# Final-norm gain tiles: when the last layer's closing routine allocates and loads them from shared slots

A Trainium2 kernel in Tile, reviewed for correctness before it was run.

## The reference

~~~python
import jax, jax.numpy as jnp
from jax import lax
import numpy as np
D_MODEL = 2048
BATCH = 1
SEQ = 256
DEPTH = 2
MLA_HEADS = 8
MLA_Q_LORA = 512
MLA_KV_LORA = 512
MLA_NOPE = 128
MLA_ROPE = 64
MLA_V = 128
MLA_QK = MLA_NOPE + MLA_ROPE
MLSTM_HEADS = 4
MLSTM_DK = 128
MLSTM_DV = 256
MLSTM_CHUNK = 128
CONV_WIDTH = 4
FORGET_BIAS = 3.0
DIL_HEADS = 16
DIL_HEAD_DIM = 128
DIL_PATTERNS = ((128, 1), (512, 4), (2048, 16))
DIL_BLOCK = 128
Q_BLOCK = 128
D_FF = 4 * D_MODEL
ROPE_THETA = 10000.0
NORM_EPS = 1e-6
N_EVEN = (DEPTH + 1) // 2
N_ODD = DEPTH // 2
EVEN_SPLIT_SIZES = (MLA_Q_LORA, MLA_KV_LORA, MLA_ROPE, 2 * MLSTM_HEADS * MLSTM_DK,
                    MLSTM_HEADS * MLSTM_DV, MLSTM_HEADS, MLSTM_HEADS, MLSTM_HEADS * MLSTM_DV)
EVEN_IN = sum(EVEN_SPLIT_SIZES)
EVEN_MIX = MLA_HEADS * MLA_V + MLSTM_HEADS * MLSTM_DV
ODD_MIX = DIL_HEADS * DIL_HEAD_DIM
kernel_name = 'hybrid_mla_mlstm_dilated_trunk'
def rms_norm(x, g):
    x32 = x.astype(jnp.float32)
    y = x32 * lax.rsqrt(jnp.mean(x32 * x32, axis=-1, keepdims=True) + NORM_EPS)
    return (y * g.astype(jnp.float32)).astype(x.dtype)
def rope(x, pos):
    d = x.shape[-1]
    half = d // 2
    inv = ROPE_THETA ** (-jnp.arange(half, dtype=jnp.float32) * 2.0 / d)
    ang = pos.astype(jnp.float32)[:, None] * inv[None, :]
    cos, sin = jnp.cos(ang), jnp.sin(ang)
    x32 = x.astype(jnp.float32)
    x1, x2 = x32[..., :half], x32[..., half:]
    return jnp.concatenate([x1 * cos - x2 * sin, x1 * sin + x2 * cos], axis=-1).astype(x.dtype)
def causal_attention(q, k, v, scale):
    B, H, S, dq = q.shape
    dv = v.shape[-1]
    nb = S // Q_BLOCK
    qb = q.reshape(B, H, nb, Q_BLOCK, dq).transpose(2, 0, 1, 3, 4)
    kpos = jnp.arange(S)
    def one_block(args):
        q_blk, i = args
        s = jnp.einsum('bhqd,bhkd->bhqk', q_blk, k).astype(jnp.float32) * scale
        qpos = i * Q_BLOCK + jnp.arange(Q_BLOCK)
        s = jnp.where(kpos[None, :] <= qpos[:, None], s, -jnp.inf)
        p = jax.nn.softmax(s, axis=-1)
        return jnp.einsum('bhqk,bhkd->bhqd', p.astype(v.dtype), v)
    out = lax.map(one_block, (qb, jnp.arange(nb)))
    return out.transpose(1, 2, 0, 3, 4).reshape(B, H, S, dv)
def causal_depthwise_conv(x, w, b):
    C = x.shape[-1]
    y = lax.conv_general_dilated(x, w[:, None, :], window_strides=(1,),
                                 padding=((CONV_WIDTH - 1, 0),),
                                 dimension_numbers=('NWC', 'WIO', 'NWC'),
                                 feature_group_count=C)
    return y + b
def mlstm_chunkwise(q, k, v, ig, lf):
    B, H, S, dk = q.shape
    dv = v.shape[-1]
    L = MLSTM_CHUNK
    nc = S // L
    def chunks(t):
        return jnp.moveaxis(t.reshape((B, H, nc, L) + t.shape[3:]), 2, 0)
    xs = (chunks(q), chunks(k), chunks(v), chunks(ig), chunks(lf))
    tril = jnp.tril(jnp.ones((L, L), dtype=bool))
    def step(carry, inp):
        C, n, m_prev = carry
        qc, kc, vc, ic, fc = inp
        b = jnp.cumsum(fc, axis=-1)
        D = b[..., :, None] - b[..., None, :] + ic[..., None, :]
        D = jnp.where(tril, D, -jnp.inf)
        m_inter = b + m_prev[..., None]
        m_row = jnp.maximum(m_inter, jnp.max(D, axis=-1))
        W = jnp.exp(D - m_row[..., None]) * jnp.einsum('bhtd,bhsd->bhts', qc, kc)
        inter = jnp.exp(m_inter - m_row)
        num = jnp.einsum('bhts,bhsv->bhtv', W, vc) + inter[..., None] * jnp.einsum('bhtd,bhdv->bhtv', qc, C)
        den = jnp.sum(W, axis=-1) + inter * jnp.einsum('bhtd,bhd->bht', qc, n)
        h = num / jnp.maximum(jnp.abs(den), jnp.exp(-m_row))[..., None]
        bL = b[..., -1]
        g = bL[..., None] - b + ic
        m_new = jnp.maximum(bL + m_prev, jnp.max(g, axis=-1))
        wk = jnp.exp(g - m_new[..., None])
        decay = jnp.exp(bL + m_prev - m_new)
        C_new = decay[..., None, None] * C + jnp.einsum('bhsd,bhsv->bhdv', kc * wk[..., None], vc)
        n_new = decay[..., None] * n + jnp.einsum('bhs,bhsd->bhd', wk, kc)
        return (C_new, n_new, m_new), h
    init = (jnp.zeros((B, H, dk, dv), jnp.float32), jnp.zeros((B, H, dk), jnp.float32),
            jnp.zeros((B, H), jnp.float32))
    _, h = lax.scan(step, init, xs)
    return jnp.moveaxis(h, 0, 2).reshape(B, H, S, dv)
def even_mixer(h, pos, w_in, q_norm, w_uq, kv_norm, w_ukv, conv_w, conv_b, b_i, b_f, w_out):
    B, S, _ = h.shape
    proj = h @ w_in
    cuts = np.cumsum(EVEN_SPLIT_SIZES)[:-1].tolist()
    c_q, c_kv, k_r, m_qk, m_v, m_i, m_f, m_o = jnp.split(proj, cuts, axis=-1)
    q = (rms_norm(c_q, q_norm) @ w_uq).reshape(B, S, MLA_HEADS, MLA_QK).transpose(0, 2, 1, 3)
    q = jnp.concatenate([q[..., :MLA_NOPE], rope(q[..., MLA_NOPE:], pos)], axis=-1)
    kv = (rms_norm(c_kv, kv_norm) @ w_ukv).reshape(B, S, MLA_HEADS, MLA_NOPE + MLA_V).transpose(0, 2, 1, 3)
    k_nope, v = kv[..., :MLA_NOPE], kv[..., MLA_NOPE:]
    k_rope = rope(k_r, pos)[:, None]
    k = jnp.concatenate([k_nope, jnp.broadcast_to(k_rope, (B, MLA_HEADS, S, MLA_ROPE))], axis=-1)
    a_out = causal_attention(q, k, v, MLA_QK ** -0.5)
    a_out = a_out.transpose(0, 2, 1, 3).reshape(B, S, MLA_HEADS * MLA_V)
    qk = jax.nn.silu(causal_depthwise_conv(m_qk, conv_w, conv_b))
    mq, mk = jnp.split(qk, 2, axis=-1)
    heads = lambda t, e: t.reshape(B, S, MLSTM_HEADS, e).transpose(0, 2, 1, 3).astype(jnp.float32)
    mq = heads(mq, MLSTM_DK)
    mk = heads(mk, MLSTM_DK) * (MLSTM_DK ** -0.5)
    mv = heads(m_v, MLSTM_DV)
    ig = (m_i + b_i).astype(jnp.float32).transpose(0, 2, 1)
    lf = jax.nn.log_sigmoid((m_f + b_f).astype(jnp.float32)).transpose(0, 2, 1)
    hm = mlstm_chunkwise(mq, mk, mv, ig, lf)
    hm = hm.transpose(0, 2, 1, 3).reshape(B, S, MLSTM_HEADS * MLSTM_DV)
    hm = (jax.nn.sigmoid(m_o.astype(jnp.float32)) * hm).astype(h.dtype)
    return jnp.concatenate([a_out, hm], axis=-1) @ w_out
def dilated_branch(q, k, v, window, dilation):
    B, H, S, dh = q.shape
    span = window // dilation
    L = S // dilation
    nb = -(-L // DIL_BLOCK)
    Lp = nb * DIL_BLOCK
    def residues(t):
        t = t.reshape(B, H, L, dilation, dh).transpose(0, 1, 3, 2, 4)
        t = jnp.pad(t, ((0, 0), (0, 0), (0, 0), (0, Lp - L), (0, 0)))
        return t.reshape(B, H, dilation, nb, DIL_BLOCK, dh)
    def band(t):
        prev = jnp.pad(t, ((0, 0), (0, 0), (0, 0), (1, 0), (0, 0), (0, 0)))[:, :, :, :nb]
        return jnp.concatenate([prev, t], axis=4)
    qb = residues(q)
    kw, vw = band(residues(k)), band(residues(v))
    s = jnp.einsum('bhrnqd,bhrnkd->bhrnqk', qb, kw).astype(jnp.float32) * (dh ** -0.5)
    qi = jnp.arange(DIL_BLOCK)[:, None]
    kj = jnp.arange(2 * DIL_BLOCK)[None, :]
    dist = DIL_BLOCK + qi - kj
    key_sub = (jnp.arange(nb)[:, None, None] - 1) * DIL_BLOCK + kj[None]
    mask = (dist >= 0) & (dist <= span) & (key_sub >= 0)
    s = jnp.where(mask, s, -jnp.inf)
    m = jnp.max(s, axis=-1, keepdims=True)
    p = jnp.exp(s - m)
    den = jnp.sum(p, axis=-1)
    o = jnp.einsum('bhrnqk,bhrnkd->bhrnqd', p.astype(vw.dtype), vw).astype(jnp.float32) / den[..., None]
    lse = m[..., 0] + jnp.log(den)
    def merge(t):
        e = t.shape[-1]
        t = t.reshape(B, H, dilation, Lp, e)[:, :, :, :L]
        return t.transpose(0, 1, 3, 2, 4).reshape(B, H, S, e)
    return merge(o), merge(lse[..., None])[..., 0]
def odd_mixer(h, pos, w_qkv, w_out):
    B, S, _ = h.shape
    qkv = (h @ w_qkv).reshape(B, S, 3, DIL_HEADS, DIL_HEAD_DIM).transpose(2, 0, 3, 1, 4)
    q, k, v = rope(qkv[0], pos), rope(qkv[1], pos), qkv[2]
    outs, lses = [], []
    for window, dilation in DIL_PATTERNS:
        o_g, lse_g = dilated_branch(q, k, v, window, dilation)
        outs.append(o_g)
        lses.append(lse_g)
    alpha = jax.nn.softmax(jnp.stack(lses), axis=0)
    o = jnp.einsum('gbhs,gbhsd->bhsd', alpha, jnp.stack(outs))
    o = o.transpose(0, 2, 1, 3).reshape(B, S, ODD_MIX).astype(h.dtype)
    return o @ w_out
def squared_relu_mlp(h, w1, w2):
    return jnp.square(jax.nn.relu(h @ w1)) @ w2
def setup_inputs(seed: int = 0) -> dict:
    key = jax.random.key(seed)
    ks = jax.random.split(key, 18)
    f32 = jnp.float32
    res = (2 * DEPTH) ** -0.5
    def dense(k, shape, fan_in, gain=1.0):
        return jax.random.normal(k, shape, f32) * (gain * fan_in ** -0.5)
    def norm_gain(k, shape):
        return 1.0 + 0.05 * jax.random.normal(k, shape, f32)
    return {
        'x': jax.random.normal(ks[0], (BATCH, SEQ, D_MODEL), f32),
        'norm_mix': norm_gain(ks[1], (DEPTH, D_MODEL)),
        'norm_mlp': norm_gain(ks[2], (DEPTH, D_MODEL)),
        'ev_w_in': dense(ks[3], (N_EVEN, D_MODEL, EVEN_IN), D_MODEL),
        'mla_q_norm': norm_gain(ks[4], (N_EVEN, MLA_Q_LORA)),
        'mla_w_uq': dense(ks[5], (N_EVEN, MLA_Q_LORA, MLA_HEADS * MLA_QK), MLA_Q_LORA),
        'mla_kv_norm': norm_gain(ks[6], (N_EVEN, MLA_KV_LORA)),
        'mla_w_ukv': dense(ks[7], (N_EVEN, MLA_KV_LORA, MLA_HEADS * (MLA_NOPE + MLA_V)), MLA_KV_LORA),
        'mlstm_conv_w': dense(ks[8], (N_EVEN, CONV_WIDTH, 2 * MLSTM_HEADS * MLSTM_DK), CONV_WIDTH),
        'mlstm_conv_b': 0.01 * jax.random.normal(ks[9], (N_EVEN, 2 * MLSTM_HEADS * MLSTM_DK), f32),
        'mlstm_b_i': 0.1 * jax.random.normal(ks[10], (N_EVEN, MLSTM_HEADS), f32),
        'mlstm_b_f': FORGET_BIAS + 0.1 * jax.random.normal(ks[11], (N_EVEN, MLSTM_HEADS), f32),
        'ev_w_out': dense(ks[12], (N_EVEN, EVEN_MIX, D_MODEL), EVEN_MIX, res),
        'od_w_qkv': dense(ks[13], (N_ODD, D_MODEL, 3 * ODD_MIX), D_MODEL),
        'od_w_out': dense(ks[14], (N_ODD, ODD_MIX, D_MODEL), ODD_MIX, res),
        'mlp_w1': dense(ks[15], (DEPTH, D_MODEL, D_FF), D_MODEL),
        'mlp_w2': dense(ks[16], (DEPTH, D_FF, D_MODEL), D_FF, res),
        'norm_final': norm_gain(ks[17], (D_MODEL,)),
    }
def reference(x, norm_mix, norm_mlp, ev_w_in, mla_q_norm, mla_w_uq, mla_kv_norm, mla_w_ukv,
              mlstm_conv_w, mlstm_conv_b, mlstm_b_i, mlstm_b_f, ev_w_out, od_w_qkv, od_w_out,
              mlp_w1, mlp_w2, norm_final):
    pos = jnp.arange(x.shape[1])
    for layer in range(DEPTH):
        i = layer // 2
        h = rms_norm(x, norm_mix[layer])
        if layer % 2 == 0:
            mix = even_mixer(h, pos, ev_w_in[i], mla_q_norm[i], mla_w_uq[i], mla_kv_norm[i],
                             mla_w_ukv[i], mlstm_conv_w[i], mlstm_conv_b[i], mlstm_b_i[i],
                             mlstm_b_f[i], ev_w_out[i])
        else:
            mix = odd_mixer(h, pos, od_w_qkv[i], od_w_out[i])
        x = x + mix
        x = x + squared_relu_mlp(rms_norm(x, norm_mlp[layer]), mlp_w1[layer], mlp_w2[layer])
    return rms_norm(x, norm_final)
_drawn_inputs = setup_inputs
def setup_inputs(seed=0):
    import zlib
    import numpy as np
    out = dict(_drawn_inputs(seed))
    spreads = {}
    factors = {'norm_mix': 4.209,
     'mla_q_norm': 8.0,
     'mla_kv_norm': 8.0,
     'mlstm_conv_b': 200.0,
     'mlstm_b_i': 24.712,
     'mlstm_b_f': 64.0}
    for name, (base, spread) in spreads.items():
        noise = np.random.default_rng([zlib.crc32(name.encode()), seed]).standard_normal(out[name].shape)
        drawn = base * np.exp(spread * noise) if base else spread * noise
        out[name] = __import__('jax').numpy.asarray(drawn.astype(out[name].dtype))
    for name, factor in factors.items():
        out[name] = (out[name] * factor).astype(out[name].dtype)
    return out
~~~

## The kernel before

This version deadlocked:

~~~text
DeadlockException: Deadlock detected!
Tile yp_19944 (needed by I-19946, InstActivation from kernel.py::883) is waiting for a slot of tag 'bt' of pool 'mlp1' (bufs=2); all of that tag's slots are held by gf1_19714, gf2_19716.
Tile z_20093 (needed by I-20094, InstMatmult from kernel.py::115) is waiting for a slot of tag 'mis' of pool 'pmis' (bufs=4); all of that tag's slots are held by ym1_19724, ym5_19725, ym6_19727, ym7_19726.
If the tiles on a line above must be live at the same time, raise bufs= for their tag or give some of them another tag.
  line 993, in kernel: nc, feeds = build(inputs)
  line 984, in build: with tile.TileContext(nc) as tc:
~~~

Parts that the change does not touch are left out, as marked.

~~~python
from contextlib import ExitStack
import numpy as np
import concourse.bass as bass
import concourse.tile as tile
from concourse import mybir
from concourse._compat import with_exitstack
F32 = mybir.dt.float32
FR = mybir.dt.float32r
AF = mybir.ActivationFunctionType
OP = mybir.AluOpType
P = 128
S = 256
NB = 2
D = 2048
KD = D // P
FF = 8192
NQ = 4
SEVEN = 7
EPS = 1e-6
BIG = -3.0e38
MLA_SCALE = 192 ** -0.5
DIL_SCALE = 128 ** -0.5
ML_SCALE = 128 ** -0.5
THETA = 10000.0
# ... lines 25 to 55 left out
def trunk(ctx: ExitStack, tc: tile.TileContext, plan, a, c_first, c_even, c_odd, out):
    nc = tc.nc
    const = ctx.enter_context(tc.tile_pool(name="const", bufs=1))
    xpool = ctx.enter_context(tc.tile_pool(name="xpool", bufs=1))
    tpool = ctx.enter_context(tc.tile_pool(name="tpool", bufs=1))
    wpool = ctx.enter_context(tc.tile_pool(name="wpool", bufs=1))
    pacc = ctx.enter_context(tc.tile_pool(name="pacc", bufs=1, space=bass.MemoryType.PSUM))
    pmis = ctx.enter_context(tc.tile_pool(name="pmis", bufs=4, space=bass.MemoryType.PSUM))
    n_t = [0]
    def t_tile():
        n_t[0] += 1
        return tpool.tile([P, 2, S], FR, name=f"T{n_t[0]}", tag="T", bufs=16)
    mpool = [None]
    def m_tile():
        n_t[0] += 1
        return mpool[0].tile([P, 2, S], FR, name=f"M{n_t[0]}", tag="M", bufs=17)
    n_a = [0]
    def acc(name, bank=None):
# ... lines 74 to 76 left out
        return pacc.tile([P, 512], F32, name=name, tag=f"acc{bank}", bufs=1)
    def mis(name):
        return pmis.tile([P, 512], F32, name=name, tag="mis")
# ... lines 80 to 86 left out
    def load(w, blocks, shape, pool=wpool, tag="raw", bufs=4):
        name, layer, row = w
        stream, tiles = plan[name, layer]
        at = sum(m for t in tiles for _, _, m in t) * P
        tiles.append([(row + k * P, c, m) for k, c, m in blocks])
        kt, n = shape
        n_w[0] += 1
        raw = pool.tile([P, kt, n], F32, name=f"wr{n_w[0]}", tag=tag, bufs=bufs)
        nc.sync.dma_start(raw, stream[at:at + P * kt * n].rearrange("(p k n) -> p k n", k=kt, n=n))
        return raw
    def halves(raw, pool=None, tag="", bufs=4):
        n_w[0] += 1
        hi = (pool or wpool).tile(list(raw.shape), FR, name=f"wh{n_w[0]}", tag=f"hi{tag}", bufs=bufs)
        lo = (pool or wpool).tile(list(raw.shape), FR, name=f"wl{n_w[0]}", tag=f"lo{tag}", bufs=bufs)
# ... lines 101 to 127 left out
    def steps_tokens(Ts, w, c0, n, evac, kt=2, order=None, name="a", split_first=False):
# ... lines 129 to 133 left out
        def make(gi, g):
            def go():
                if gi == 0:
                    box["a"] = [acc(f"{name}{b}") for b in range(NB)]
                hi, lo = weights(w, g[0], len(g), c0, n)
                for j, k in enumerate(g):
                    mm_tokens(box["a"], n, Ts[k], hi[:, j, :], lo[:, j, :],
                              gi == 0 and j == 0, gi == len(groups) - 1 and j == len(g) - 1)
                if gi == len(groups) - 1:
                    evac(box["a"])
            return go
        return [make(gi, g) for gi, g in enumerate(groups)]
    def steps_seven(pool, H, pairs, w, c, early, late, name="y", hold=()):
        box = {}
        rest = [k for k in range(len(H) // 2) if k not in pairs and k not in hold]
        def seven(k):
# ... lines 150 to 155 left out
            def go_a():
# ... lines 157 to 162 left out
                ta = pool.tile([P, 2, 512], F32, name=f"ta{n_w[0]}", tag="ta", bufs=1)
                tb = pool.tile([P, 2, 512], F32, name=f"tb{n_w[0]}", tag="tb", bufs=1)
# ... lines 165 to 174 left out
            def go_b():
                if first:
                    box["c"] = {i: acc(f"{name}c{i[0]}{i[1]}", n) for n, i in enumerate(((1, 0), (0, 1), (0, 0)))}
                m, cc = box["m"], box["c"]
                product(m[6], 6, *t[2], 0, last)
# ... lines 180 to 184 left out
            return [go_a, go_b]
        def eight(k, j):
            def go():
                cc = box["c"]
# ... lines 189 to 198 left out
            return go
        return [seven(k) for k in pairs], [[eight(k, j) for j in range(2)] for k in rest]
    def steps_feats(Ts, w, c0, evac, n=256, name="f", kt=4, bank=None):
        box = {}
        groups = [range(i, i + kt) for i in range(0, len(Ts), kt)]
        def make(gi, g):
# ... lines 205 to 212 left out
            return go
        return [make(gi, g) for gi, g in enumerate(groups)]
    def both(pool, out, ac, name):
        t = pool.tile([P, S], F32, name=f"bt_{name}", tag="bt", bufs=2)
        nc.scalar.activation(t, ac[:, S:], AF.Copy)
        nc.vector.tensor_add(out, ac[:, :S], t)
    def rotate(pool, out, y, cos, sin, name):
        u = pool.tile([P, S], F32, name=f"ro_{name}", tag="ro", bufs=2)
# ... lines 221 to 233 left out
    x = [[xpool.tile([P, 512], F32, name=f"x{b}{c}") for c in range(4)] for b in range(NB)]
    cols = const.tile([P, 120], F32, name="cols")
    nc.scalar.dma_start(cols, a["vectors"])
    first = const.tile([P, 2 * P], F32, name="first")
# ... lines 238 to 242 left out
    neg_half = const.tile([P, 8], F32, name="neg_half")
    nc.vector.memset(neg_half, -0.5)
    ones = const.tile([P, P], F32, name="ones")
    nc.vector.memset(ones, 1.0)
    junk = const.tile([P, 512], F32, name="junk")
    nc.scalar.activation(junk[:, 0:8], neg_half, AF.Square)
    class Norm:
        def __init__(self, gain, base, name):
            self.gain, self.base, self.name = gain, base, name
            self.ss = const.tile([P, NB, 4], F32, name=f"ss_{name}", tag="ss", bufs=2)
            self.var = const.tile([P, NB], F32, name=f"var_{name}", tag="var", bufs=2)
# ... lines 254 to 257 left out
        def load(self, ks):
            n, g, j0 = len(ks), ks[0] // 2, ks[0] % 2
            raw = x[g % 2][g // 2].rearrange("p (j t) -> p j t", j=2)[:, j0:j0 + n, :]
            nc.sync.dma_start(raw, a["x_t"][g, :, j0:j0 + n, :])
            for j, k in enumerate(ks):
                self.T[k] = t_tile()
                split_to(self.T[k], raw[:, j, :], col(self.gain, self.base + k))
        def turn(self, c):
            for h in range(2):
# ... lines 267 to 272 left out
                for f in range(2):
                    k = c * 4 + h * 2 + f
                    self.T[k] = t_tile()
                    split_to(self.T[k], ps[:, f * S:(f + 1) * S], col(self.gain, self.base + k))
        def close(self):
            s = const.tile([P, NB], F32, name=f"s_{self.name}", tag="s_sum", bufs=2)
            nc.vector.tensor_reduce(s, self.ss, mybir.AxisListType.X, OP.add)
            nc.vector.tensor_scalar(self.var, s, 1.0 / D, EPS, OP.mult, OP.add)
        def rstd(self):
            r = const.tile([P, NB], F32, name=f"rstd_{self.name}", tag="rstd", bufs=2)
            nc.gpsimd.tensor_tensor(r, self.var, neg_half[:, :NB], OP.pow)
            return r
        def inv_var(self):
            r = const.tile([P, NB], F32, name=f"iv_{self.name}", tag="rstd", bufs=2)
            nc.vector.reciprocal(r, self.var)
            return r
    def attn_scores(pool, ps, mask, scale, name):
        s = pool.tile([P, 384], F32, name=f"s_{name}", tag="s", bufs=2)
        m = pool.tile([P, 6], F32, name=f"m_{name}", tag="m", bufs=3)
        for b, (lo, hi) in enumerate(((0, P), (P, 384))):
            nc.vector.tensor_tensor_reduce(s[:, lo:hi], ps[:, lo:hi], mask[:, lo:hi], 1.0, -3.4e38,
                                           OP.add, OP.max, m[:, b:b + 1])
        nc.vector.tensor_scalar(m[:, 2:4], m[:, 0:2], -scale, None, OP.mult)
        return s, m
    def attn_probs(pool, s, m, scale, name):
        p = s
        r = pool.tile([P, 2], F32, name=f"r_{name}", tag="r", bufs=3)
        for b, (lo, hi) in enumerate(((0, P), (P, 384))):
            nc.scalar.activation(p[:, lo:hi], s[:, lo:hi], AF.Exp, bias=m[:, 2 + b:3 + b], scale=scale,
                                 accum_out=m[:, 4 + b:5 + b])
        nc.vector.reciprocal(r, m[:, 4:6])
        for b, (lo, hi) in enumerate(((0, P), (P, 384))):
            nc.vector.tensor_scalar(p[:, lo:hi], p[:, lo:hi], r[:, b:b + 1], None, OP.mult)
        return p
    def attn_turn(pool, p, name):
# ... lines 308 to 311 left out
        pT = pool.tile([P, 384], F32, name=f"pT_{name}", tag="pT", bufs=2)
        nc.scalar.activation(pT, ps[:, :384], AF.Copy)
        return pT
    def attn_out(pT, v0, v1, name):
# ... lines 316 to 318 left out
        T = m_tile()
        split_to(T, ps[:, 0:S])
        return T
    def token_row(pool, column, name):
# ... lines 323 to 325 left out
        r = pool.tile([P, S], F32, name=f"{name}_s")
        nc.vector.tensor_copy(r, ps[:, :S])
        return r
    def run(*streams):
        for st in streams:
            for go in st:
                go()
    def weave(main, side):
        done = 0
        for i, go in enumerate(main):
            go()
            want = (i + 1) * len(side) // max(1, len(main))
# ... lines 338 to 342 left out
    def woven(main, side):
        done = 0
        for i, go in enumerate(main):
            want = -(-(i + 1) * len(side) // len(main))
            run(side[done:want])
# ... lines 348 to 356 left out
    def even_layer(norm):
        w_in, w_uq, w_ukv, w_out = ((n, 0, 0) for n in ("ev_w_in", "mla_w_uq", "mla_w_ukv", "ev_w_out"))
        st = ExitStack()
        mpool[0] = st.enter_context(tc.tile_pool(name="ev_mix", bufs=1))
        big = st.enter_context(tc.tile_pool(name="ev_big", bufs=1))
        sm = st.enter_context(tc.tile_pool(name="ev_small", bufs=1))
        even_c = sm.tile([P, 1536], F32, name="even_c")
# ... lines 364 to 367 left out
        X = Late(norm.T)
        R = {}
        cn = big.tile([P, NB, 1088], F32, name="cn", tag="big")
        css = sm.tile([P, 4], F32, name="css")
# ... lines 372 to 377 left out
        def latents():
# ... lines 379 to 382 left out
            cv = sm.tile([P, 4], F32, name="cv")
            nc.vector.tensor_scalar(cv, css, 1.0 / 512, EPS, OP.mult, OP.add)
            cr = sm.tile([P, 4], F32, name="cr")
# ... lines 386 to 390 left out
            t = sm.tile([P, NB, 64], F32, name="krt")
            u = sm.tile([P, NB, 64], F32, name="kru")
# ... lines 393 to 396 left out
            kr = sm.tile([P, NB, 2, P], F32, name="kr")
# ... lines 398 to 403 left out
        def latents_turn():
            for j, name in enumerate(("mla_q_norm", "mla_kv_norm")):
                cT[j] = []
                for h in range(2):
# ... lines 408 to 412 left out
                    for f in range(2):
                        T = m_tile()
# ... lines 415 to 420 left out
            krT = sm.tile([P, 2 * S], F32, name="krT_s")
            nc.vector.tensor_copy(krT, ps)
            R["krT"] = krT
        gt = sm.tile([P, NB, 8], F32, name="gt")
        og = big.tile([P, NB, 1024], F32, name="og")
# ... lines 426 to 439 left out
        def gates():
            gb = sm.tile([P, NB, 8], F32, name="gb")
# ... lines 442 to 444 left out
            l = sm.tile([P, NB, 4], F32, name="lfa")
# ... lines 446 to 448 left out
            mn = sm.tile([P, NB, 4], F32, name="lfm")
            nc.vector.tensor_scalar(mn, f, 0.0, None, OP.min)
            lf = sm.tile([P, NB, 4], F32, name="lf")
# ... lines 452 to 457 left out
            bc = sm.tile([P, NB, 4], F32, name="bc")
            nc.vector.tensor_copy(bc[:, 0], ps[:, 0:4])
            nc.vector.tensor_copy(bc[:, 1], ps1[:, 0:4])
            am = sm.tile([P, NB, 4], F32, name="am")
# ... lines 462 to 468 left out
        mx = sm.tile([P, NB, 4], F32, name="mx")
        def maxima(h):
            def go():
                ps = rows(R["a"], h, f"ar{h}")
                j = sm.tile([P, 384], F32, name=f"arj{h}", tag="s", bufs=2)
# ... lines 474 to 478 left out
        def maxima_end():
            nc.vector.tensor_scalar(mx, mx, 0.0, None, OP.max)
            t = sm.tile([P, NB, 4], F32, name="mrow")
            nc.vector.tensor_add(t, mx, R["b"])
            e = sm.tile([P, NB, 4], F32, name="emr")
            nc.scalar.activation(e, t, AF.Exp, scale=-1.0)
            R["emr"] = e
        E = {}
        def decay(h):
            def go():
                ps = rows(mx, h, f"mr{h}")
                e = big.tile([P, 384], F32, name=f"E{h}", tag="E", bufs=4)
# ... lines 491 to 496 left out
        QK = {}
        pads = []
        def evac_qk(c):
            def go(f, ac):
                i = c * 2 + f
                t = sm.tile([P, S], F32, name=f"qt{i}", tag="w", bufs=6)
                both(sm, t, ac, f"c{i}")
                m = sm.tile([P, S + 3], F32, name=f"qm{i}", tag="w", bufs=6)
                nc.vector.memset(m[:, 0:3], 0.0)
                nc.vector.tensor_mul(m[:, 3:], t, R["rrow"])
                y = sm.tile([P, S], F32, name=f"qy{i}", tag="w", bufs=6)
# ... lines 508 to 512 left out
                g = sm.tile([P, S], F32, name=f"qg{i}", tag="w", bufs=6)
                nc.scalar.activation(g, y, AF.Sigmoid)
                q = big.tile([P, S], F32, name=f"QK{i}", tag="QK", bufs=8)
# ... lines 516 to 526 left out
        def v_ones():
            R["va"] = va = big.tile([P, NB, 4, 258], F32, name="va", tag="big")
# ... lines 529 to 539 left out
        HM = {}
        def ml_out(h):
            def go():
                va = R["va"]
                for b in range(NB):
# ... lines 545 to 551 left out
                    dn = sm.tile([P, 2], F32, name=f"dn{h}{b}", tag="dn", bufs=3)
# ... lines 553 to 556 left out
                    hm = sm.tile([P, S], F32, name=f"hm{h}{b}", tag="w", bufs=6)
# ... lines 558 to 561 left out
        def ml_turn(h):
            def go():
# ... lines 564 to 568 left out
                for f in range(2):
                    T = m_tile()
# ... lines 571 to 573 left out
        QT, KT, QR, V = {}, {}, {}, {}
        def pair(p):
            def evac_qn(f, ac):
                if f == 0:
                    QT[p] = sm.tile([P, 512], F32, name=f"QT{p}", tag="QT", bufs=2)
                both(sm, QT[p][:, f * S:(f + 1) * S], ac, f"qn{p}{f}")
            def evac_k(f, ac):
                if f == 0:
                    KT[p] = sm.tile([P, 512], F32, name=f"KT{p}", tag="KT", bufs=2)
                both(sm, KT[p][:, f * S:(f + 1) * S], ac, f"k{p}{f}")
            def evac_qr(f, ac):
                y = sm.tile([P, S], F32, name=f"qr{p}", tag="w", bufs=6)
                both(sm, y, ac, f"qr{p}")
                QR[p] = sm.tile([P, S], F32, name=f"QR{p}", tag="QR", bufs=2)
                rotate(sm, QR[p], y, rope_c, rope_s, f"qr{p}")
            def evac_v(ac):
                V[p] = sm.tile([P, NB, 256], F32, name=f"V{p}", tag="V", bufs=2)
# ... lines 591 to 597 left out
            return (steps_feats(cT[0], w_uq, nope, evac_qn, name="un")
                    + steps_feats(cT[0], w_uq, rope, evac_qr, n=128, name="ur")
                    + steps_feats(cT[1], w_ukv, keys, evac_k, name="uk")
                    + steps_tokens(cT[1], w_ukv, vals, 256, evac_v, kt=4, name="uv"))
        AT = {}
        def at_a(h):
            def go():
                p, i = h // 2, h % 2
                ps = mis(f"as{h}")
                q, k = QT[p][:, i * S:(i + 1) * S], KT[p][:, i * S:(i + 1) * S]
                qr, kr = QR[p], R["krT"][:, i * S:(i + 1) * S]
                for lo, qs, n in ((0, slice(0, P), P), (P, slice(P, S), S)):
                    nc.tensor.matmul(ps[:, lo:lo + n], q[:, qs], k[:, 0:n], start=True, stop=False)
                    nc.tensor.matmul(ps[:, lo:lo + n], qr[:, qs], kr[:, 0:n], start=False, stop=True)
                s, m = attn_scores(sm, ps, causal, MLA_SCALE, f"a{h}")
                AT[h] = attn_probs(sm, s, m, MLA_SCALE, f"a{h}")
            return go
        def at_b(h):
            def go():
                AT[h] = attn_turn(sm, AT[h], f"a{h}")
            return go
        def at_c(h):
            def go():
                p, i = h // 2, h % 2
                mix[h] = attn_out(AT[h], V[p][:, 0, i * P:(i + 1) * P], V[p][:, 1, i * P:(i + 1) * P], f"a{h}")
            return go
        def chunk_c(i):
            c0 = 364 * i
            n = min(364, 1088 - c0)
            return steps_tokens(X, w_in, c0, n, evac_c(c0, n), name="c")
        def chunk_r(i):
            return steps_tokens(X, w_in, 3136 + 344 * i, 344, evac_r(i, 344), name="r")
        def chunk_qk(c):
            return steps_feats(X, w_in, 1088 + 256 * c, evac_qk(c), name="qk")
        def chunk_v(c):
            return steps_tokens(X, w_in, 2112 + 512 * c, 512, evac_v(c), name="v")
        held = []
        start = steps_tokens(X, w_in, 0, 364, held.append, name="c", split_first=True)
        for i, go in enumerate(start):
            norm.load([i] if i < 2 else [2 * i - 2, 2 * i - 1])
            go()
        nxt = chunk_c(1)
        for g in range(KD // 2):
            if g < 4:
                for b in range(NB):
                    nc.sync.dma_start(x[b][g], a["x"][0, b * P:(b + 1) * P, g * 512:(g + 1) * 512])
                norm.stats(g)
            elif g == 5:
                nc.sync.dma_start(first, c_first)
                nc.sync.dma_start(even_c, c_even)
                norm.close()
                R["rstd"] = norm.rstd()
                evac_c(0, 364)(held[0])
            nxt[g]()
        run(chunk_c(2))
        weave(chunk_r(0), [latents, latents_turn, lambda: R.update(rrow=token_row(sm, R["rstd"], "rrow"))])
        weave(pair(0), [gates])
        weave(chunk_r(1), [maxima(h) for h in range(4)] + [maxima_end])
        weave(chunk_r(2), [at_a(0), decay(0), at_b(0), at_a(1), decay(1), at_c(0), at_b(1), decay(2), at_c(1), decay(3)])
        run(pair(1))
        weave(chunk_qk(0), [at_a(2), out_gate, at_b(2)])
        weave(chunk_qk(1), [at_a(3), at_c(2), at_b(3), at_c(3)])
        run(pair(2))
        weave(chunk_qk(2), [at_a(4), at_b(4)])
        weave(chunk_qk(3), [v_ones, at_a(5), at_c(4), at_b(5), at_c(5)])
        run(pair(3))
        weave(chunk_v(0), [ml_scores(0), at_a(6), ml_scores(1), at_b(6), ml_scores(2), at_c(6)])
        weave(chunk_v(1), [at_a(7), ml_out(0), ml_turn(0), at_b(7), ml_out(1), ml_scores(3), at_c(7), ml_turn(1)])
        def evac_out(c):
            def go(ac):
                for b in range(NB):
                    nc.vector.tensor_add(x[b][c], ac[b], x[b][c])
            return go
        return mix, w_out, evac_out, [ml_out(2), ml_out(3), ml_turn(2), ml_turn(3)], st
    def odd_layer(norm):
        w_qkv, w_out = ("od_w_qkv", 0, 0), ("od_w_out", 0, 0)
        st = ExitStack()
        mpool[0] = st.enter_context(tc.tile_pool(name="od_mix", bufs=1))
        sm = st.enter_context(tc.tile_pool(name="od_small", bufs=1))
        odd_c = sm.tile([P, 896], F32, name="odd_c")
        nc.gpsimd.dma_start(odd_c, c_odd)
        dil = odd_c[:, 0:384]
        X = Late(norm.T)
        norm.close()
        rstd = norm.rstd()
        N = {}
        rope = []
        def tables():
            row = token_row(sm, rstd, "orow")
            for i in range(2):
                t = sm.tile([P, S], F32, name=f"orope{i}")
                nc.vector.tensor_mul(t, odd_c[:, 384 + i * S:384 + (i + 1) * S], row)
                rope.append(t)
        def evac_qk(g, w, j):
            def go(f, ac):
                if f == 0:
                    N["T" + w, g, j] = sm.tile([P, 512], F32, name=f"T{w}{g}{j}", tag="T" + w, bufs=3)
                y = sm.tile([P, S], F32, name=f"y{w}{g}{j}{f}", tag="y", bufs=2)
                both(sm, y, ac, f"{w}{g}{j}{f}")
                rotate(sm, N["T" + w, g, j][:, f * S:(f + 1) * S], y, rope[0], rope[1], f"{w}{g}{j}{f}")
            return go
        def evac_v(g):
            def go(ac):
                v = sm.tile([P, NB, 512], F32, name=f"v{g}", tag="v", bufs=2)
                for b in range(NB):
                    nc.scalar.activation(v[:, b, :], ac[b], AF.Copy, scale=rstd[:, b:b + 1])
                N["v", g] = v
            return go
        mix = [None] * 16
        AT = {}
        def at_a(h):
            def go():
                g, i = h // 4, h % 4
                sl = (i % 2) * S
                q, k = N["Tq", g, i // 2][:, sl:sl + S], N["Tk", g, i // 2][:, sl:sl + S]
                ps = mis(f"os{h}")
                nc.tensor.matmul(ps[:, 0:P], q[:, 0:P], k[:, 0:P], start=True, stop=True)
                nc.tensor.matmul(ps[:, P:384], q[:, P:S], k, start=True, stop=True)
                s, m = attn_scores(sm, ps, dil, DIL_SCALE, f"o{h}")
                AT[h] = attn_probs(sm, s, m, DIL_SCALE, f"o{h}")
            return go
        def at_b(h):
            def go():
                AT[h] = attn_turn(sm, AT[h], f"o{h}")
            return go
        def at_c(h):
            def go():
                g, i = h // 4, h % 4
                v = N["v", g]
                mix[h] = attn_out(AT[h], v[:, 0, i * P:(i + 1) * P], v[:, 1, i * P:(i + 1) * P], f"o{h}")
            return go
        def side(g):
            h = 4 * g
            return [at_a(h), at_a(h + 1), at_b(h), at_a(h + 2), at_b(h + 1), at_c(h), at_a(h + 3), at_b(h + 2),
                    at_c(h + 1), at_b(h + 3), at_c(h + 2), at_c(h + 3)]
        def group(g):
            return (sum([steps_feats(X, w_qkv, 2048 * i + 512 * g + 256 * j, evac_qk(g, w, j), name=w)
                         for i, w in enumerate("qk") for j in range(2)], [])
                    + steps_tokens(X, w_qkv, 4096 + 512 * g, 512, evac_v(g), name="v"))
        g0 = group(0)
        run(g0[:2], [lambda: norm.turn(2), lambda: norm.turn(3)], g0[2:3], [tables], g0[3:])
        for g in range(1, 4):
            weave(group(g), side(g - 1))
        def evac_out(c):
            def go(ac):
                for b in range(NB):
                    nc.vector.tensor_add(x[b][c], ac[b], x[b][c])
            return go
        return mix, w_out, evac_out, side(3), st
    def two_chunks(T, w, c, evac, ks):
        box = {}
        groups = [ks[i:i + 2] for i in range(0, len(ks), 2)]
        def make(gi, g, j):
            def go():
                if gi == 0:
                    box[j] = [acc(f"o{b}") for b in range(NB)]
                hi, lo = weights(w, g[0], 2, (c + j) * 512, 512)
                for i, k in enumerate(g):
                    mm_tokens(box[j], 512, T[k], hi[:, i, :], lo[:, i, :],
                              gi == 0 and i == 0, gi == len(groups) - 1 and i == 1)
                if gi == len(groups) - 1:
                    evac(c + j)(box[j])
            return go
        return [make(gi, g, j) for gi, g in enumerate(groups) for j in range(2)]
    def project(mix, w_out, evac, side, norm):
        T = Late(mix)
        main = two_chunks(T, w_out, 0, evac, list(range(16)))
        n = 12
        weave(main[:n], side)
        run(main[n:])
        norm.stats(0)
        norm.stats(1)
        c2 = steps_tokens(T, w_out, 1024, 512, evac(2), name="o")
        weave(c2, [lambda: norm.turn(0), lambda: norm.turn(1)])
        norm.stats(2)
        c3 = steps_tokens(T, w_out, 1536, 512, evac(3), name="o")
        weave(c3, [lambda: norm.turn(2)])
        norm.stats(3)
    def finish(H, wq, early, scale, sm):
        gfs = []
        for i, (o, n, tag, bufs) in enumerate(((0, 1024, "hp", 1), (1024, 512, "bt", 2), (1536, 512, "bt", 2))):
            g = sm.tile([P, n], F32, name=f"gf{i}", tag=tag, bufs=bufs)
            nc.gpsimd.dma_start(g, a["norm_final"][o:o + n].rearrange("(o d) -> o d", o=1).to_broadcast([P, n]))
            gfs.append((o, n, g))
        def gf(lo, hi):
            return next(g[:, lo - o:hi - o] for o, n, g in gfs if o <= lo < o + n)
        NF = len(H)
        ss = [sm.tile([P, 5], F32, name=f"ss_f{b}") for b in range(NB)]
        def stats(b, i, v):
            nc.scalar.activation(junk[:, :v.shape[-1]], v, AF.Square, accum_out=ss[b][:, i:i + 1])
        def gain(c):
            def go():
                for b in range(NB):
                    nc.vector.tensor_mul(x[b][c], x[b][c], gf(c * 512, (c + 1) * 512))
            return go
        def add(b, c, lo, hi, ac):
            v = x[b][c][:, lo:hi]
            nc.vector.scalar_tensor_tensor(v, ac[:, lo:hi], scale["s"][:, b:b + 1], v, OP.mult, OP.add)
        for c in range(2):
            for b in range(NB):
                stats(b, c, x[b][c])
        hold = [NF // 2 - 2, NF // 2 - 1]
        box = {}
        seven, eight = steps_seven(sm, H, [0, 1, 2], wq, 1024, early, box.update, hold=hold)
        weave(sum([a + b for a, b in zip(seven, eight)], []), [gain(0), gain(1)])
        w = {(k, j): weights(wq, 2 * k, 2, 1024 + 512 * j, 512) for j in range(2) for k in hold}
        for b in range(NB):
            pieces = [(0, 0, 512), (1, 0, 512)] if b == 0 else [(0, 0, 512), (1, 0, 256), (1, 256, 512)]
            t = sm.tile([P, 3], F32, name=f"var_f{b}")
            for i, (j, lo, hi) in enumerate(pieces):
                ac, v = box[b, j] if lo == 0 else mis("z"), x[b][2 + j][:, lo:hi]
                for k in hold:
                    h, l = w[k, j]
                    for e in range(2):
                        mm_three(ac[:, lo:hi], operand(H[2 * k + e], b), (h[:, e, lo:hi], l[:, e, lo:hi]),
                                 lo > 0 and k == hold[0] and e == 0, k == hold[-1] and e == 1)
                add(b, 2 + j, lo, hi, ac)
                if hi < 512:
                    add(b, 2 + j, hi, 512, ac)
                stats(b, 2 + i, v)
                if i == len(pieces) - 2:
                    nc.vector.tensor_reduce(t[:, 0:1], ss[b][:, :3 + i], mybir.AxisListType.X, OP.add)
                    nc.vector.tensor_scalar(t[:, 1:2], t[:, 0:1], 1.0 / D, EPS, OP.mult, OP.add)
                if i < len(pieces) - 1:
                    nc.vector.tensor_mul(v, v, gf(1024 + 512 * j + lo, 1024 + 512 * j + hi))
            nc.vector.scalar_tensor_tensor(t[:, 0:1], ss[b][:, 1 + len(pieces):2 + len(pieces)], 1.0 / D, t[:, 1:2],
                                           OP.mult, OP.add)
            nc.gpsimd.tensor_tensor(t[:, 2:3], t[:, 0:1], neg_half[:, :1], OP.pow)
            r = t[:, 2:3]
            rows = slice(b * P, (b + 1) * P)
            _, lo, hi = pieces[-1]
            nc.vector.tensor_scalar(x[b][0], x[b][0], r, None, OP.mult)
            nc.sync.dma_start(out[0, rows, 0:512], x[b][0])
            nc.scalar.activation(x[b][2], x[b][2], AF.Copy, scale=r)
            nc.scalar.dma_start(out[0, rows, 1024:1536], x[b][2])
            nc.vector.scalar_tensor_tensor(x[b][3][:, lo:hi], x[b][3][:, lo:hi], r, gf(1536 + lo, 1536 + hi),
                                           OP.mult, OP.mult)
            if lo > 0:
                nc.vector.tensor_scalar(x[b][3][:, :lo], x[b][3][:, :lo], r, None, OP.mult)
            nc.sync.dma_start(out[0, rows, 1536:2048], x[b][3])
            nc.scalar.activation(x[b][1], x[b][1], AF.Copy, scale=r)
            nc.scalar.dma_start(out[0, rows, 512:1024], x[b][1])
    def mlp(layer, norm, nxt):
        st = ExitStack()
        sm = st.enter_context(tc.tile_pool(name=f"mlp{layer}", bufs=1))
        X = Late(norm.T)
        scale = {}
        NF = FF // NQ // P
        def evac_h(H):
            def make(c):
                box = {}
                def go(f, ac):
                    t = sm.tile([P, 512], F32, name="bt_h", tag="bt", bufs=2)
                    nc.scalar.activation(t, ac, AF.Copy)
                    u = sm.tile([P, S], F32, name="hu", tag="hu", bufs=2)
                    nc.vector.tensor_add(u, t[:, :S], t[:, S:])
                    nc.scalar.activation(u, u, AF.Relu)
                    if c >= SEVEN:
                        nc.scalar.activation(u, u, AF.Square)
                        H[2 * c + f] = sm.tile([P, 2, S], FR, name="ht", tag="ht", bufs=2 * (NF // 2 - SEVEN))
                        split_to(H[2 * c + f], u)
                        return
                    if f == 0:
                        box["r"] = sm.tile([P, 8, P], F32, name="hp", tag="hp", bufs=1)
                    r = box["r"]
                    dst = r[:, 1:3, :] if f == 0 else r[:, 0:4:3, :]
                    v = u.rearrange("p (b t) -> p b t", b=NB)
                    nc.scalar.activation(dst, v, AF.Square)
                    if f == 1:
                        nc.vector.tensor_tensor(r[:, 4:6, :], r[:, 1:3, :], r[:, 2:4, :], OP.subtract)
                        nc.vector.tensor_tensor(r[:, 6, :], r[:, 5, :], r[:, 1, :], OP.subtract)
                        nc.vector.tensor_tensor(r[:, 7, :], r[:, 0, :], r[:, 6, :], OP.add)
                        pt = sm.tile([P, 2, 8, P], FR, name="pt", tag="pt", bufs=SEVEN)
                        nc.scalar.activation(pt[:, 0], r, AF.Copy)
                        nc.vector.tensor_tensor(pt[:, 1], r, pt[:, 0].bitcast(F32), OP.subtract)
                        H[2 * c], H[2 * c + 1] = (pt, 0), (pt, 1)
                return go
            return make
        def early_y(c):
            def go(m1, m5, m6, m7):
                def add(b, j, src):
                    v = x[b][c + j]
                    nc.vector.scalar_tensor_tensor(v, src, scale["s"][:, b:b + 1], v, OP.mult, OP.add)
                p = sm.tile([P, 512], F32, name="yp", tag="bt", bufs=2)
                q = sm.tile([P, 512], F32, name="yq", tag="bt", bufs=2)
                nc.scalar.activation(p, m1, AF.Copy)
                add(0, 0, m1)
                nc.vector.tensor_add(p, m6, p)
                nc.vector.tensor_add(q, m7, p)
                nc.vector.tensor_sub(p, m5, p)
                add(1, 0, q)
                nc.vector.tensor_sub(q, m5, q)
                add(0, 1, p)
                add(1, 1, q)
            return go
        def late_y(c):
            def go(cc):
                for b, j in ((1, 1), (1, 0), (0, 1), (0, 0)):
                    v = x[b][c + j]
                    nc.vector.scalar_tensor_tensor(v, cc[b, j], scale["s"][:, b:b + 1], v, OP.mult, OP.add)
            return go
        def blocks(q, H):
            ev = evac_h(H)
            def block(i):
                def go():
                    run(steps_feats(X, ("mlp_w1", layer, 0), q * (FF // NQ) + i * P,
                                    lambda f, ac: ev[i // 2](i % 2, ac), n=P, name="h", kt=8, bank=3))
                return go
            ev = [ev(c) for c in range(NF // 2)]
            return [block(i) for i in range(NF)], ev
        H = [None] * NF
        hs, ev = blocks(0, H)
        steps = steps_feats(X, ("mlp_w1", layer, 0), 0, ev[0], name="h")
        run(steps[:3])
        norm.turn(3)
        run(steps[3:])
        norm.close()
        scale["s"] = norm.inv_var()
        for c in range(1, NF // 4):
            run(steps_feats(X, ("mlp_w1", layer, 0), c * 256, ev[c], name="h"))
        for q in range(NQ):
            last = q == NQ - 1
            wq = ("mlp_w2", layer, q * (FF // NQ))
            seven, eight = steps_seven(sm, H, list(range(SEVEN - 1)), wq, 0, early_y(0), late_y(0))
            woven(hs[NF // 2:], sum(seven, []))
            run(*eight)
            if last and nxt is None:
                finish(H, wq, early_y(2), scale, sm)
                break
            pairs = list(range(3 if last else SEVEN))
            seven, eight = steps_seven(sm, H, pairs, wq, 1024, early_y(2), late_y(2))
            if last:
                nxt.stats(0)
                nxt.stats(1)
                steps = sum([a + b for a, b in zip(seven, eight)] + eight[len(seven):], [])
                run(steps[:-1], [lambda: nxt.turn(0)], steps[-1:], [lambda: nxt.turn(1)])
                break
            H = [None] * NF
            hs, _ = blocks(q + 1, H)
            sv = sum(seven, [])
            woven(hs[:NF // 2], sv)
            run(*eight)
        if nxt is not None:
            nxt.stats(2)
            nxt.stats(3)
        return st
    n0 = Norm("norm_mix", 0, "mix0")
    n1 = Norm("norm_mlp", 0, "mlp0")
    mix, w_out, ev, side, st = even_layer(n0)
    project(mix, w_out, ev, side, n1)
    st.close()
    n2 = Norm("norm_mix", 16, "mix1")
    mlp(0, n1, n2).close()
    n3 = Norm("norm_mlp", 16, "mlp1")
    mix, w_out, ev, side, st = odd_layer(n2)
    project(mix, w_out, ev, side, n3)
    st.close()
    mlp(1, n3, None).close()
_WEIGHTS = ("ev_w_in", "mla_w_uq", "mla_w_ukv", "ev_w_out", "od_w_qkv", "od_w_out", "mlp_w1", "mlp_w2")
_VECTORS = ("norm_mix", "norm_mlp", "mla_q_norm", "mla_kv_norm", "mlstm_conv_w", "mlstm_conv_b")
_COLUMN = {"norm_mix": 0, "norm_mlp": 32, "mla_q_norm": 64, "mla_kv_norm": 68, "mlstm_conv_w": 72,
           "mlstm_conv_b": 104}
def build(arrays):
    import concourse.bacc as bacc
    nc = bacc.Bacc("TRN2", target_bir_lowering=False, num_devices=1)
    a = {n: np.asarray(v) for n, v in arrays.items()}
    feeds, args, plan = {}, {}, {}
    def give(name, v):
        v = np.ascontiguousarray(v)
        feeds["in_" + name] = v
        args[name] = nc.dram_tensor("in_" + name, v.shape, F32, kind="ExternalInput").ap()
    give("x", a["x"])
    give("x_t", a["x"][0].reshape(S, KD // 2, 2, P).transpose(1, 3, 2, 0))
    give("vectors", np.concatenate(
        [a[n].reshape(-1, P).T for n in _VECTORS]
        + [np.broadcast_to(a[n].reshape(1, 4), (P, 4)) for n in ("mlstm_b_i", "mlstm_b_f")], 1))
    give("norm_final", a["norm_final"])
    for name in _WEIGHTS:
        for layer in range(a[name].shape[0]):
            flat = nc.dram_tensor(f"in_{name}{layer}", (a[name][layer].size,), F32, kind="ExternalInput").ap()
            plan[name, layer] = (flat, [])
    consts = []
    for i, v in enumerate(_shape_constants()):
        feeds[f"const_{i}"] = v
        consts.append(nc.dram_tensor(f"const_{i}", v.shape, F32, kind="ExternalInput").ap())
    out = nc.dram_tensor("out_0", (1, S, D), F32, kind="ExternalOutput").ap()
# ... lines 984 to 996 left out
~~~

## The change

The last MLP ends in `finish`, which applies the final RMS norm while the last output columns are still being accumulated. Its three gain tiles borrow slots from the `hp` and `bt` tags of the MLP pool so that they need no space of their own. The change loads the first gain tile up front. The two `bt` tiles are loaded only after the woven seven-product and eight-product steps, whose early evacuation also uses `bt`.

~~~diff
--- before.py
+++ after.py
@@ -774,12 +774,13 @@
         weave(c3, [lambda: norm.turn(2)])
         norm.stats(3)
     def finish(H, wq, early, scale, sm):
         gfs = []
-        for i, (o, n, tag, bufs) in enumerate(((0, 1024, "hp", 1), (1024, 512, "bt", 2), (1536, 512, "bt", 2))):
-            g = sm.tile([P, n], F32, name=f"gf{i}", tag=tag, bufs=bufs)
+        def gain_tile(o, n, tag, bufs):
+            g = sm.tile([P, n], F32, name=f"gf{o}", tag=tag, bufs=bufs)
             nc.gpsimd.dma_start(g, a["norm_final"][o:o + n].rearrange("(o d) -> o d", o=1).to_broadcast([P, n]))
             gfs.append((o, n, g))
+        gain_tile(0, 1024, "hp", 1)
         def gf(lo, hi):
             return next(g[:, lo - o:hi - o] for o, n, g in gfs if o <= lo < o + n)
         NF = len(H)
         ss = [sm.tile([P, 5], F32, name=f"ss_f{b}") for b in range(NB)]
@@ -798,9 +799,11 @@
                 stats(b, c, x[b][c])
         hold = [NF // 2 - 2, NF // 2 - 1]
         box = {}
         seven, eight = steps_seven(sm, H, [0, 1, 2], wq, 1024, early, box.update, hold=hold)
-        weave(sum([a + b for a, b in zip(seven, eight)], []), [gain(0), gain(1)])
+        weave(sum([s + e for s, e in zip(seven, eight)], []), [gain(0), gain(1)])
+        gain_tile(1024, 512, "bt", 2)
+        gain_tile(1536, 512, "bt", 2)
         w = {(k, j): weights(wq, 2 * k, 2, 1024 + 512 * j, 512) for j in range(2) for k in hold}
         for b in range(NB):
             pieces = [(0, 0, 512), (1, 0, 512)] if b == 0 else [(0, 0, 512), (1, 0, 256), (1, 256, 512)]
             t = sm.tile([P, 3], F32, name=f"var_f{b}")
~~~

## The check

The check is the build for the chip, then a run in the instruction-level simulator with its race detector on. The run must end, and the outputs must be finite and agree with the reference within bounds. The ways it can end:

A. it passes
B. a data race: two accesses to the same memory (SBUF, PSUM or DRAM) that nothing orders, a PSUM bank conflict among them
C. a semaphore race: a wait that different increments can meet, or an increment or clear that is not ordered with a wait and can change what the wait sees
D. deadlock or hang: instructions wait on each other for ever, whether the build finds the cycle, the simulator stops, or the run times out
E. NaN or inf turns up in an output or on the way
F. wrong values: finite, but they differ from the reference by more than the check allows
G. a read of memory that was never written or still holds another tile's data, or an access out of bounds
H. the build refuses the kernel: no space, an operand or instruction that the hardware rules do not allow, or a check of the builder such as low-precision accumulation
I. the chip stops the program with an error

## The review, before the run

**Slots of `bt` (bufs=2).** This is the riskiest place. The users in the last quarter are `bt_h` and `yp` and `yq` of `early_y(0)`, then `yp` and `yq` of `early_y(2)`, and now the two gain tiles. Slots go in order of first write, so the gain tiles come last.
- `early_y(2)` is traced inside `weave(sum([s + e ...` and needs two slots. The earlier holders are finished by then: the hidden blocks of this quarter are done and `early_y(0)` has run.
- Its last readers, `add(0, 1, p)` and `add(1, 1, q)`, need only the PSUM products, the scale and `x[b][3]`. None of them needs a gain tile.
- `gain_tile(1024, ...)` and `gain_tile(1536, ...)` then take the two released slots and keep them to the end. No `bt` tile follows, so the first reported line is gone.

**Slots of `mis` (bufs=4).** `ym1`, `ym5`, `ym6` and `ym7` hold all four until `early_y(2)` reads them. The only later request is `mis("z")` for token block 1. It was stuck only because the early evacuation was stuck.

**Slots of `hp` (bufs=1).** The first gain tile is 1024 fp32, the same size as `[P, 8, P]`. The last `hp` of `evac_h` is consumed into `pt` before `finish`. This tile was not among the stuck ones in the report.

**Slots of `hi`/`lo` (bufs=4).** `w` keeps four pairs live: two held k times two column halves. That is exactly four, with no later `weights` call. The woven steps before it release theirs through matmuls that do not wait on `bt`.

**Accumulators.** The four `box[b, j]` banks stay live to the end, and nothing in the tail asks for another `acc`.

**Lookup order in Python.** `gain(0)` and `gain(1)` run inside the weave and ask for columns 0 to 1024, which the first entry of `gfs` covers. Columns 1024 to 2048 are asked for only in the final loop, after both later calls. `a` is never rebound in `finish`, so `gain_tile` sees the outer dictionary.

**Data hazards.** The gain DMA overwrites bytes that ScalarE and VectorE used for `yp` and `yq`. The pool's release dependency orders it, and each `tensor_mul` that reads a gain depends on that DMA. GpSimd runs the later `pow` behind the DMA issue, with no cycle back to VectorE.

**Statistics.** Block 0 reduces columns 0–2 of `ss` and adds column 3. Block 1 reduces 0–3 and adds 4. Column 4 of block 0 is neither written nor read. Each `Square` comes before the gain multiply on the same slice.

**Gain coverage.** Block 0 multiplies chunk 2 early and all of chunk 3 in the final fused op. Block 1 multiplies chunk 2 and the first 256 columns of chunk 3 early, the last 256 in the fused op, and scales `[:lo]` separately. Each column gets its gain once and `r` once.

**Weights.** Pairs 0–2, rest 3–5 and hold 6–7 cover k = 0..7 once for columns 1024–2048. The host stream follows the recorded plan.

**Least trusted place.** This is the split of `box[1, 1]`. The held matmuls extend only columns 0:256. `add(b, 2 + j, hi, 512, ac)` reads the other half as a partial sum with no closing matmul on those columns, and `z` supplies the rest. The sum is right: old partial plus held products. The Trainium skill's PSUM page says `last_mm` has no observable effect on hardware and that a synchronised mid-group read is allowed there, so the missing stop should not matter on a chip. `z` opens with a start flag at `lo > 0`, and only its written columns 256:512 are read.

This tail has never got past the build, which leaves some risk in parts not shown. Pool sizes per tag are unchanged, so space should not change.

Chances: A 82%, B 1%, C 1%, D 5%, E 1%, F 5%, G 2%, H 2%, I 1%.

Forecast: A.

## The result

The version passed the check. It also gave the right result on a Trainium2 chip.

## Why

The failed version fixes what the change had to cure. There the gain DMAs at the top of `finish` came first in code order, and `gf1_19714` and `gf2_19716` took both `bt` slots. The woven early evacuation came later, and its `yp_19944` waited for one of them.

The gains could not be released first. They were read only in the closing loop, after `add` on `x[b][2]` and `x[b][3]`. Within `finish` those chunks are first updated by `early_y(2)`, which needs `yp` or `yq` for all its updates but `add(0, 0, m1)`: `nc.vector.tensor_add(q, m7, p)` comes before `add(1, 0, q)`. So the later tile waited on the gains, and each gain had readers that waited on the later tiles.

The second reported line followed from the first. `ym1`, `ym5`, `ym6` and `ym7` hold the four `mis` slots until `early_y(2)` reads them. `mis("z")` comes after them in code order and could not get a slot.

**`bt`, two slots.** Now `yp` and `yq` are written first, inside the weave. Their last reads are `add(0, 1, p)` and `add(1, 1, q)`, which need PSUM products, the scale and `x`, but no gain. Then `gain_tile(1024, 512, "bt", 2)` and its neighbour take the slots. No `bt` tile comes later in the kernel, so holding both to the end blocks nobody. The release of `yp` and `yq` orders each gain DMA behind their readers.

Moving just one of the two loads would probably not have been enough. With one gain still at the top, `yp` would take the other slot and `yq` would wait on a gain whose last read needs the work of `yq`. Not run.

**Lookup of a gain.** `gf` searches `gfs` when it is called. `gain(0)` and `gain(1)` run in the weave and ask only for columns 0 to 1024, which `gain_tile(0, 1024, "hp", 1)` has already entered. Columns from 1024 on are asked for after both later calls. A load placed behind its first `gf` call would have made `next` fail while the kernel is traced. Not run.

**`hp`, one slot.** The first gain stays at the top of `finish`. The hidden blocks that use `hp` are all earlier in code order and no later tile uses the tag, so early loading is harmless here.

**The renamed loop variables.** `s + e` replaces `a + b` in a list comprehension, which has its own scope. `a["norm_final"]` in `gain_tile` means the outer dictionary either way.

**The split last accumulator.** For block 1, `add(b, 2 + j, hi, 512, ac)` reads the right half of `box[1, 1]`, which no held product enters, and `z` adds those products on the same columns. The left half receives its held products directly. Each column is therefore complete once, and the pass and the chip result agree with that.

**Statistics and gain.** Block 0 reduces three entries of `ss` and adds entry 3; block 1 reduces four and adds entry 4. The sum of squares on each slice precedes its gain multiply. The fused last operation supplies gain and `r` only for the final piece.

The evidence does not settle how near the outputs came to the bounds, what the later loads cost in time, or whether moving one of the two loads alone would have sufficed. The body of `weights` is left out and that of `steps_seven` is left out in part, so their slot use is supported by the pass rather than read in full.

## On a chip

A simulator pass alone would leave open whether a read of a partial sum with no closing matmul on its columns, as on `box[1, 1]`, behaves the same on silicon; the Trainium skill's page on PSUM says hardware allows a synchronised read of a partial sum and that `last_mm` has no observable effect. The chip run here gave the right result, which closes that for this run; whether every engine timing on a chip would do the same rests on nothing shown.

## The review in hindsight

The forecast was right. The deciding step was "None of them needs a gain tile", said of the last readers of `yp` and `yq`, together with "No `bt` tile follows". The first shows that the new holders can wait without closing a cycle; the second shows that they may then keep the slots to the end.

The review also treated the `mis` line of the failed run as a consequence rather than a second fault, which the pass confirms. It did not spell out why the old gains could not be released before `yp`, namely that their readers sit behind the updates of `x[b][2]` and `x[b][3]`; that would have made the closing argument complete. The 5% kept for a deadlock was fair for a tail that no build had completed.

## What to carry to other kernels

When a long-lived tile borrows slots from a tag with short-lived users, place its first write after the last of those users in code order, and check that their last readers need nothing from it. Check too that no later tile of the tag is requested. When a deadlock report has several lines, ask which wait would clear once another does: here the line on `mis` went away with the line on `bt`.
